# A change to a kernel

A Trainium2 kernel in Tile. Each change is traced through the code before it is run; then its result is given, and at the end why.

## The inputs

From the reference program:

~~~python
D_MODEL = 2048
BATCH = 1
SEQ = 256
DEPTH = 2
HEAD_DIM = 128
ROPE_THETA = 10000.0
GRID_W = 64
BLOCK = 128
EPS = 1e-6
NEG_INF = -1e30
A_HEADS = 4
A_KV = 2
A_WINDOW = 128
B_HEADS = 4
B_KV = 4
B_PATTERNS = ((128, 1), (512, 4), (2048, 16))
C_HEADS = 4
C_KV = 2
D_HEADS = 4
D_KV = 4
NA_ROWS = 8
NA_COLS = 16
MIXER_HEADS = ((A_HEADS, A_KV), (B_HEADS, B_KV), (C_HEADS, C_KV), (D_HEADS, D_KV))
N_BRANCH = 4
BRANCH_W = A_HEADS * HEAD_DIM
IN_COLS = sum((2 * h + 2 * kv) * HEAD_DIM for h, kv in MIXER_HEADS)
kernel_name = "hybrid_gated_parallel_mixers_encoder"
_drawn_inputs = setup_inputs
def setup_inputs(seed: int = 0) -> dict:
    key = jax.random.key(seed)
    ks = jax.random.split(key, 14)
    nrm = jax.random.normal
    f32 = jnp.float32
    return {
        "x": nrm(ks[0], (BATCH, SEQ, D_MODEL), f32),
        "c": nrm(ks[1], (BATCH, D_MODEL), f32),
        "norm_g": 1.0 + 0.02 * nrm(ks[2], (DEPTH, D_MODEL), f32),
        "w_ada": nrm(ks[3], (DEPTH, D_MODEL, 3 * D_MODEL), f32) * D_MODEL ** -0.5,
        "b_ada": 0.01 * nrm(ks[4], (DEPTH, 3 * D_MODEL), f32),
        "w_in": nrm(ks[5], (DEPTH, D_MODEL, IN_COLS), f32) * D_MODEL ** -0.5,
        "a_sink": nrm(ks[6], (DEPTH, A_HEADS), f32),
        "c_q_norm": 1.0 + 0.02 * nrm(ks[7], (DEPTH, HEAD_DIM), f32),
        "c_k_norm": 1.0 + 0.02 * nrm(ks[8], (DEPTH, HEAD_DIM), f32),
        "d_rel_bias": 0.1 * nrm(ks[9], (DEPTH, D_HEADS, 2 * NA_ROWS - 1, 2 * NA_COLS - 1), f32),
        "w_gate_merge": nrm(ks[10], (DEPTH, D_MODEL, N_BRANCH * D_MODEL), f32) * D_MODEL ** -0.5,
        "w_branch": nrm(ks[11], (DEPTH, N_BRANCH, BRANCH_W, D_MODEL), f32) * BRANCH_W ** -0.5,
        "w_out": nrm(ks[12], (DEPTH, D_MODEL, D_MODEL), f32) * D_MODEL ** -0.5,
        "final_g": 1.0 + 0.02 * nrm(ks[13], (D_MODEL,), f32),
    }
def setup_inputs(seed=0):
    import zlib
    import numpy as np
    out = dict(_drawn_inputs(seed))
    spreads = {}
    factors = {'norm_g': 4.406,
     'b_ada': 4.149,
     'a_sink': 8.0,
     'c_q_norm': 8.0,
     'c_k_norm': 8.0,
     'd_rel_bias': 5.105,
     'final_g': 2.791}
    for name, (base, spread) in spreads.items():
        noise = np.random.default_rng([zlib.crc32(name.encode()), seed]).standard_normal(out[name].shape)
        drawn = base * np.exp(spread * noise) if base else spread * noise
        out[name] = __import__('jax').numpy.asarray(drawn.astype(out[name].dtype))
    for name, factor in factors.items():
        out[name] = (out[name] * factor).astype(out[name].dtype)
    return out
~~~

## The kernel

This version passes the check below.

~~~python
import math
from contextlib import ExitStack
import numpy as np
import concourse.bass as bass
import concourse.tile as tile
from concourse import mybir
from concourse._compat import with_exitstack
F32 = mybir.dt.float32
F32R = mybir.dt.float32r
AF = mybir.ActivationFunctionType
ALU = mybir.AluOpType
AX = mybir.AxisListType
P = 128
DM = 2048
SEQ = 256
DEPTH = 2
HD = 128
NT = SEQ // P
KT = DM // P
CH = 512
NCH = DM // CH
EPS = 1e-6
NEG = -1e30
SCALE = HD ** -0.5
GRID_W = 64
NA_ROWS, NA_COLS = 8, 16
ADA_GROUPS = ((2, 3, 3, 4, 4), (4, 4, 4, 4))
START_ORDER = (0, 1, 2, 9, 8, 7, 6, 5, 4, 3, 13, 12, 11, 10)
BRANCHES = ((4, 2, 0), (4, 4, 3), (4, 2, 7), (4, 4, 10))
@with_exitstack
def trunk_kernel(ctx: ExitStack, tc: tile.TileContext, a, out):
    nc = tc.nc
    def pool(name, bufs, **kw):
        return ctx.enter_context(tc.tile_pool(name=name, bufs=bufs, **kw))
    PSUM = bass.MemoryType.PSUM
    const = pool("const", 1)
    wraw = pool("wraw", 3)
    wsp = pool("wsp", 3)
    big = pool("big", 1)
    adap = pool("adap", 2)
    qkp = pool("qkp", 2)
    one = pool("one", 1)
    two = pool("two", 2)
    sm = pool("sm", 4)
    ps_acc = pool("ps_acc", 4, space=PSUM)
    ps_s = pool("ps_s", 1, space=PSUM)
    ps_t = pool("ps_t", 2, space=PSUM)
    def load_const(name, shape, src):
        t = const.tile(shape, F32, name=name)
        nc.scalar.dma_start(t, src)
        return t
    ident = load_const("ident", [P, P], a["ident"])
    ones = const.tile([P, P], F32, name="ones")
    nc.gpsimd.memset(ones, 1.0)
    ccol = load_const("ccol", [P, KT], a["c"])
    csil = const.tile([P, KT], F32, name="csil")
    nc.scalar.activation(csil, ccol, AF.Silu)
    cb = const.tile([P, DM], F32, name="cb")
    crow = one.tile([1, DM], F32, name="gate")
    nc.sync.dma_start(crow, a["c_row"])
    for q in range(NCH):
        ps = ps_t.tile([P, 4, P], F32, name="T").rearrange("p a b -> p (a b)")
        nc.tensor.matmul(ps, ones[0:1, :], crow[:, q * CH:(q + 1) * CH], start=True, stop=True)
        nc.scalar.activation(cb[:, q * CH:(q + 1) * CH], ps, AF.Silu)
    def late_consts():
        return (load_const("rope1", [P, 2, NT, HD // 2], a["rope1"]),
                load_const("mask_a", [P, SEQ + P], a["mask_a"]), load_const("mask_b", [P, SEQ + P], a["mask_b"]))
    rope1 = mask_a = mask_b = None
    xscr = nc.dram_tensor("x_scratch", [NT, P, DM], F32, kind="Internal").ap()
    hold = []
    def load_w(src):
        raw = wraw.tile([P, 4, CH], F32, name="wr")
        tc.keep_in_program_order(nc.sync.dma_start(raw, src))
        if hold:
            hold[1] -= 1
            if hold[1] < 1:
                hold.clear()
        parts = []
        for h in range(2):
            hi = wsp.tile([P, 2, CH], F32R, name="wh", bufs=4)
            lo = wsp.tile([P, 2, CH], F32R, name="wl", bufs=4)
            r = raw[:, 2 * h:2 * h + 2, :]
            nc.scalar.copy(hi, r)
            if hold and (h or hold[1] < 2):
                with tc.issue_after(hold[0]):
                    nc.vector.tensor_sub(lo, r, hi.bitcast(F32))
            else:
                nc.vector.tensor_sub(lo, r, hi.bitcast(F32))
            parts += [(hi[:, 0, :], lo[:, 0, :]), (hi[:, 1, :], lo[:, 1, :])]
        return parts
    def split_to(dst_h, dst_l, src):
        nc.scalar.copy(dst_h, src)
        return nc.vector.tensor_sub(dst_l, src, dst_h.bitcast(F32))
    def mm3(ps, xh, xl, w, start, stop):
        wh, wl = w
        nc.tensor.matmul(ps, xh, wh, start=start, stop=False)
        nc.tensor.matmul(ps, xh, wl, start=False, stop=False)
        nc.tensor.matmul(ps, xl, wh, start=False, stop=stop)
    side = []
    def advance():
        while side:
            try:
                next(side[0])
                return
            except StopIteration:
                side.pop(0)
    def finish(done):
        while not done():
            advance()
    def dense(actT, srcs, skew=False):
        ps = [ps_acc.tile([P, CH], F32, name="acc") for _ in range(NT)]
        n = 4 * len(srcs)
        body = srcs[:2] if skew else srcs
        for kg, src in enumerate(body):
            w = load_w(src)
            background()
            for j in range(4):
                k = 4 * kg + j
                for t in range(NT):
                    mm3(ps[t], actT[t][0][:, k, :], actT[t][1][:, k, :], w[j], k == 0, k == n - 1)
            advance()
        if skew:
            w = load_w(srcs[2]) + load_w(srcs[3])
            for t in range(NT):
                for k in range(8, n):
                    mm3(ps[t], actT[t][0][:, k, :], actT[t][1][:, k, :], w[k - 8], False, k == n - 1)
        return ps
    def rsqrt(dst, src, n, mul):
        v = sm.tile([P, 8], F32, name="rs_v")[:, :n]
        nc.vector.tensor_scalar(v, src, mul, EPS, op0=ALU.mult, op1=ALU.add)
        s = sm.tile([P, 8], F32, name="rs_s")[:, :n]
        nc.scalar.activation(s, v, AF.Sqrt)
        y = sm.tile([P, 8], F32, name="rs_y")[:, :n]
        nc.vector.reciprocal(y, s)
        t = sm.tile([P, 8], F32, name="rs_t")[:, :n]
        nc.vector.tensor_mul(t, y, y)
        nc.vector.tensor_mul(t, t, v)
        nc.vector.tensor_scalar(t, t, -0.5, 1.5, op0=ALU.mult, op1=ALU.add)
        nc.vector.tensor_mul(dst, y, t)
    pending = []
    credit = [0.0, 0.0]
    def background():
        credit[0] += credit[1]
        while credit[0] >= 1.0:
            credit[0] -= 1.0
            if pending:
                pending.pop(0)()
    def ada_load(src, early=False):
        if early:
            raw = two.tile([P, 2048], F32, name="yT")
        else:
            raw = wraw.tile([P, 4, CH], F32, name="wr").rearrange("p a b -> p (a b)")
        tc.keep_in_program_order(nc.sync.dma_start(raw, src))
        return raw
    def ada_norm(l, early):
        shift = one.tile([P, KT], F32, name="shift", bufs=2)
        gs = one.tile([P, KT], F32, name="gs", bufs=2)
        bcol = one.tile([P, 2, KT], F32, name="bcol", bufs=2)
        nc.scalar.dma_start(bcol, a["b_cols"][l])
        g = one.tile([P, KT], F32, name="gcol", bufs=2)
        nc.scalar.dma_start(g, a["g_cols"][l])
        groups = []
        c0 = 0
        for m in ADA_GROUPS[l]:
            steps = []
            for i in range(2 * m):
                def step(i=i, m=m, c0=c0):
                    raw = ada_load(a["w_ada_n"][l, 2 * c0 + i], early and i % 2 == 0)
                    k = c0 + i // 2
                    nc.vector.scalar_tensor_tensor(raw, raw, 1.0, cb, op0=ALU.mult, op1=ALU.mult,
                                                   accum_out=(shift if i % 2 else gs)[:, k:k + 1])
                    if i == 2 * m - 1:
                        c = slice(c0, c0 + m)
                        nc.vector.tensor_add(gs[:, c], gs[:, c], bcol[:, 1, c])
                        nc.vector.scalar_tensor_tensor(gs[:, c], gs[:, c], 1.0, g[:, c], op0=ALU.add, op1=ALU.mult)
                        nc.vector.tensor_add(shift[:, c], shift[:, c], bcol[:, 0, c])
                steps.append(step)
            groups.append((c0, m, steps))
            c0 += m
        return gs, shift, groups
    def ada_gate(l):
        box = {}
        steps = []
        for q in range(NCH):
            for kb in range(4):
                def step(q=q, kb=kb):
                    if kb == 0:
                        if q:
                            total(q - 1)
                        else:
                            box["gate"] = one.tile([P, DM], F32, name="gate")
                            nc.scalar.dma_start(box["gate"], a["b_gate"][l:l + 1, :].to_broadcast([P, DM]))
                        acc = box["acc"] = adap.tile([P, CH], F32, name="ada_acc")
                    acc = box["acc"]
                    raw = ada_load(a["w_ada_g"][l, kb, q].rearrange("p a b -> p (a b)"), False)
                    for j in range(4):
                        k = 4 * kb + j
                        r = raw[:, j * CH:(j + 1) * CH]
                        if k == 0:
                            nc.vector.tensor_scalar(acc, r, csil[:, 0:1], None, op0=ALU.mult)
                        else:
                            nc.vector.scalar_tensor_tensor(acc, r, csil[:, k:k + 1], acc, op0=ALU.mult, op1=ALU.add)
                steps.append(step)
        def total(q):
            ps = ps_t.tile([P, 4, P], F32, name="T").rearrange("p a b -> p (a b)")
            nc.tensor.matmul(ps, ones, box["acc"], start=True, stop=True)
            g = box["gate"][:, q * CH:(q + 1) * CH]
            nc.vector.tensor_add(g, ps, g)
            if q == NCH - 1:
                box["done"] = True
        steps.append(lambda: total(NCH - 1))
        return box, steps
    def act_tiles():
        return [(big.tile([P, KT, P], F32R, name=f"aT_h{t}"), big.tile([P, KT, P], F32R, name=f"aT_l{t}"))
                for t in range(NT)]
    def normed(hT, x, rstd, gs, shift, c0, m, act):
        for t in range(NT):
            xn = two.tile([P, CH], F32, name="xn", tag="t2k", bufs=4)[:, :m * P]
            src = x[t][:, c0 * P:(c0 + m) * P]
            if act:
                nc.scalar.activation(xn, src, AF.Copy, scale=rstd[t])
            else:
                nc.vector.tensor_scalar(xn, src, rstd[t], None, op0=ALU.mult)
            ps = ps_t.tile([P, 4, P], F32, name="T")
            for j in range(m):
                nc.tensor.transpose(ps[:, j, :], xn[:, j * P:(j + 1) * P], ident)
            hf = two.tile([P, 4, P], F32, name="hf", tag="t2k", bufs=4)
            for j in range(m):
                k = c0 + j
                if act or j % 2:
                    nc.scalar.activation(hf[:, j, :], ps[:, j, :], AF.Identity, scale=gs[:, k:k + 1],
                                         bias=shift[:, k:k + 1])
                else:
                    nc.vector.tensor_scalar(hf[:, j, :], ps[:, j, :], gs[:, k:k + 1], shift[:, k:k + 1],
                                            op0=ALU.mult, op1=ALU.add)
            ins = split_to(hT[t][0][:, c0:c0 + m, :], hT[t][1][:, c0:c0 + m, :], hf[:, :m, :]).ins
            if not act and c0 == 0 and t == 0:
                hold[:] = [ins, 3]
    def rope(dst, src, t, nh):
        cos, sin = (rope1[:, i, t, None, :].to_broadcast([P, nh, HD // 2]) for i in range(2))
        t1 = two.tile([P, 4, HD], F32, name="rp1", tag="t2k", bufs=4)[:, :nh, :]
        t2 = two.tile([P, 4, HD], F32, name="rp2", tag="t2k", bufs=4)[:, :nh, :]
        lo, hi = slice(0, HD // 2), slice(HD // 2, HD)
        for d in (lo, hi):
            nc.vector.tensor_mul(t1[:, :, d], src[:, :, d], cos)
        nc.vector.tensor_mul(t2[:, :, lo], src[:, :, hi], sin)
        nc.vector.tensor_mul(t2[:, :, hi], src[:, :, lo], sin)
        nc.vector.tensor_sub(dst[:, :, lo], t1[:, :, lo], t2[:, :, lo])
        nc.vector.tensor_add(dst[:, :, hi], t1[:, :, hi], t2[:, :, hi])
    def axial_rope(dst, src, t, nh, tab):
        cos, sin = tab[:, 0, t, :], tab[:, 1, t, :]
        t1 = two.tile([P, 4, HD], F32, name="rp1", tag="t2k", bufs=4)[:, :nh, :]
        t2 = two.tile([P, 4, HD], F32, name="rp2", tag="t2k", bufs=4)[:, :nh, :]
        nc.vector.tensor_mul(t1, src, cos[:, None, :].to_broadcast([P, nh, HD]))
        e = HD // 4
        for b in range(2):
            for s in range(2):
                o = b * 2 * e
                d = slice(o + s * e, o + (s + 1) * e)
                f = slice(o + (1 - s) * e, o + (2 - s) * e)
                nc.vector.tensor_mul(t2[:, :, d], src[:, :, f], sin[:, None, d].to_broadcast([P, nh, e]))
        nc.vector.tensor_add(dst, t1, t2)
    def to_heads(dstT, src, t, nh):
        ps = ps_t.tile([P, 4, P], F32, name="T")
        for h in range(nh):
            nc.tensor.transpose(ps[:, h, :], src[:, h, :], ident)
        nc.scalar.copy(dstT[:, :, t * P:(t + 1) * P], ps[:, :nh, :])
    def head_norm(src, nh):
        ss = sm.tile([P, 8], F32, name="hn_ss")[:, :nh]
        junk = two.tile([P, CH], F32, name="hn_j", tag="t2k", bufs=4)[:, :HD]
        for h in range(nh):
            nc.scalar.activation(junk, src[:, h, :], AF.Square, accum_out=ss[:, h:h + 1])
        r = sm.tile([P, 8], F32, name="hn_r")[:, :nh]
        rsqrt(r, ss, nh, 1.0 / HD)
        return r
    def heads_state(nkv):
        return {
            "qT": qkp.tile([P, 4, SEQ], F32, name="qT"),
            "kT": qkp.tile([P, nkv, SEQ], F32, name=f"kT{nkv}", bufs=1),
            "v": qkp.tile([P, NT, nkv * HD], F32, name=f"v{nkv}", bufs=1),
            "sg": qkp.tile([P, NT, 4 * HD], F32, name="sg"),
        }
    def put_gate(st, src):
        for t in range(NT):
            nc.scalar.activation(st["sg"][:, t, :], src[t], AF.Silu)
    def put_v(st, src):
        for t in range(NT):
            w = src[t].shape[-1]
            nc.scalar.copy(st["v"][:, t, :w], src[t])
    def put_qk(n, dstT, src, nh, ctab, gi, in_sbuf):
        rots = []
        for t in range(NT):
            s = src[t].rearrange("p (h d) -> p h d", d=HD)
            if n == 3 and in_sbuf:
                rots.append(s)
                continue
            rot = two.tile([P, 4, HD], F32, name="rot", tag="t2k", bufs=4)[:, :nh, :]
            if n == 3:
                nc.scalar.copy(rot, s)
            elif n == 2:
                r = head_norm(s, nh)
                axial_rope(rot, s, t, nh, ctab[gi])
                nc.vector.tensor_mul(rot, rot, r[:, :, None].to_broadcast([P, nh, HD]))
            else:
                rope(rot, s, t, nh)
            rots.append(rot)
        def stages():
            for t in range(NT):
                to_heads(dstT[:, :nh, :], rots[t], t, nh)
            yield
        side.append(stages())
    def inproj(l, n, hT, ctab, given=None):
        nh, nkv, c0 = BRANCHES[n]
        st = given.pop("st", None) if given else None
        if st is None:
            st = heads_state(nkv)
        def chunk(c):
            if given and c in given:
                return given[c]
            return dense(hT, [a["w_in"][l - 1, kg, c0 + c] for kg in range(4)])
        put_gate(st, chunk(2 if nkv == 2 else 3))
        if nkv == 4:
            src = chunk(2)
            if src is not None:
                put_v(st, src)
        src = chunk(1)
        if nkv == 2:
            put_v(st, [s[:, 2 * HD:] for s in src])
        put_qk(n, st["kT"], [s[:, :nkv * HD] for s in src], nkv, ctab, 1, bool(given))
        put_qk(n, st["qT"], chunk(0), nh, ctab, 0, bool(given))
        return st
    def start(x, stats, ada, hT):
        gs, shift, groups = ada
        sa, sb = heads_state(2), heads_state(4)
        S = ps_s.tile([P, 2, NT, SEQ], F32, name="S").rearrange("p a t k -> p a (t k)")
        res = [[S[:, t, :] for t in range(NT)], [ps_acc.tile([P, CH], F32, name="acc") for _ in range(NT)]]
        pc = [one.tile([P, 2, NT, CH], F32, name=nm) for nm in ("gate", "dbias")]
        flat = lambda x: x.rearrange("p a b -> p (a b)").rearrange("p (a b) -> p a b", a=NT)
        part = {2: sa["sg"], 6: sb["sg"], 5: sb["v"], 4: flat(sb["kT"]), 3: flat(sb["qT"]),
                10: pc[0][:, 0], 11: pc[0][:, 1], 12: pc[1][:, 0], 13: pc[1][:, 1]}
        late = {}
        units = [0, [], []]
        anchor = [None]
        def weight():
            i = units[0]
            if i % 4 == 0 and i:
                units[1] = load_w(a["w_start"][i // 4])
            units[0] += 1
            return units[1][i % 4]
        def chunk(c, k0, m):
            w = [weight() for _ in range(m)]
            if c < 2:
                for j in range(m):
                    for t in range(NT):
                        mm3(res[c][t], hT[t][0][:, k0 + j, :], hT[t][1][:, k0 + j, :], w[j],
                            k0 + j == 0, k0 + j == KT - 1)
                return
            if c in (7, 8, 9) and not late:
                pq = two.tile([P, 2, NT, CH], F32, name="yT")
                late.update({9: pq[:, 0], 8: pq[:, 1], 7: two.tile([P, NT, CH], F32, name="pr")})
                part.update(late)
            for t in range(NT):
                ps = ps_acc.tile([P, CH], F32, name="acc")
                for j in range(m):
                    mm3(ps, hT[t][0][:, k0 + j, :], hT[t][1][:, k0 + j, :], w[j], j == 0, j == m - 1)
                dst = part[c][:, t, :]
                if k0 == 0:
                    anchor[0] = nc.scalar.copy(dst, ps).ins
                else:
                    nc.vector.tensor_add(dst, ps, dst)
        for s in groups[0][2]:
            s()
        units[1] = load_w(a["w_start"][0])
        rstd = [inv_rms(ss, inv_rms_head(ss)) for ss in stats]
        for g, (k0, m, _) in enumerate(groups):
            normed(hT, x, rstd, gs, shift, k0, m, True)
            if g + 1 == len(groups):
                break
            steps = list(groups[g + 1][2])
            n, done = len(steps), 0
            for i, c in enumerate(START_ORDER):
                while done < min(n, -(-(i + 1) * n // 12)):
                    steps[done]()
                    done += 1
                chunk(c, k0, m)
        for c in START_ORDER[:3]:
            chunk(c, k0, m)
        def rest():
            for c in START_ORDER[3:]:
                chunk(c, k0, m)
                advance()
        tiles = lambda x: [x[:, t, :] for t in range(NT)]
        A = {"st": sa, 0: res[0], 1: res[1], 2: tiles(part[2])}
        B = {"st": sb, 0: tiles(part[3]), 1: tiles(part[4]), 2: None, 3: tiles(part[6])}
        C = {i: tiles(part[7 + i]) for i in range(3)}
        D = {i: tiles(part[10 + i]) for i in range(4)}
        return A, B, C, D, rest, anchor[0]
    def attention(n, st, dbias, sink, out):
        nkv = BRANCHES[n][1]
        heads = [[(2 * hp + j, 2 * hp + j if nkv == 4 else hp) for j in range(2)] for hp in range(2)]
        prs, rds = [], []
        for hp in range(2):
            S = ps_s.tile([P, 2, NT, SEQ], F32, name="S")
            for j, (h, kv) in enumerate(heads[hp]):
                for t in range(NT):
                    nc.tensor.matmul(S[:, j, t, :], st["qT"][:, h, t * P:(t + 1) * P], st["kT"][:, kv, :],
                                     start=True, stop=True)
            mx = sm.tile([P, 2, NT], F32, name="mx")
            nm = sm.tile([P, 2, NT], F32, name="nm")
            pr = two.tile([P, 2, NT, SEQ], F32, name="pr")
            if n == 2:
                nc.vector.tensor_reduce(mx, S, axis=AX.X, op=ALU.max)
                nc.vector.tensor_scalar(nm, mx, -SCALE, None, op0=ALU.mult)
                src, sc = S, SCALE
            else:
                if n == 3:
                    nc.vector.scalar_tensor_tensor(pr.rearrange("p h t k -> p (h t k)"),
                                                   S.rearrange("p h t k -> p (h t k)"), SCALE,
                                                   dbias[:, 2 * hp:2 * hp + 2].rearrange("p h t k -> p (h t k)"),
                                                   op0=ALU.mult, op1=ALU.add)
                else:
                    m = mask_a if n == 0 else mask_b
                    for t in range(NT):
                        bias = m[:, None, (1 - t) * P:(1 - t) * P + SEQ].to_broadcast([P, 2, SEQ])
                        nc.vector.scalar_tensor_tensor(pr[:, :, t, :], S[:, :, t, :], SCALE, bias,
                                                       op0=ALU.mult, op1=ALU.add)
                nc.vector.tensor_reduce(mx, pr, axis=AX.X, op=ALU.max)
                if n == 0:
                    sk = sink[:, 2 * hp:2 * hp + 2, None].to_broadcast([P, 2, NT])
                    nc.vector.tensor_max(mx, mx, sk)
                nc.vector.tensor_scalar(nm, mx, -1.0, None, op0=ALU.mult)
                src, sc = pr, 1.0
            den = sm.tile([P, 2, NT], F32, name="den")
            for j in range(2):
                for t in range(NT):
                    nc.scalar.activation(pr[:, j, t, :], src[:, j, t, :], AF.Exp, bias=nm[:, j, t:t + 1], scale=sc,
                                         accum_out=den[:, j, t:t + 1])
            if n == 0:
                es = sm.tile([P, 2, NT], F32, name="es")
                nc.vector.tensor_add(es, sk, nm)
                nc.scalar.activation(es, es, AF.Exp)
                nc.vector.tensor_add(den, den, es)
            rd = sm.tile([P, 2, NT], F32, name="rd")
            nc.vector.reciprocal(rd, den)
            prs.append(pr)
            rds.append(rd)
            yield
        for hp in range(2):
            pTs = []
            for j in range(2):
                pp = ps_t.tile([P, 4, P], F32, name="T")
                for t in range(NT):
                    for kt in range(NT):
                        nc.tensor.transpose(pp[:, 2 * t + kt, :], prs[hp][:, j, t, kt * P:(kt + 1) * P], ident)
                pT = two.tile([P, 4, P], F32, name="pT")
                nc.scalar.copy(pT, pp)
                pTs.append(pT)
            yield
            O = ps_t.tile([P, 4, P], F32, name="T")
            for j, (h, kv) in enumerate(heads[hp]):
                for t in range(NT):
                    for kt in range(NT):
                        nc.tensor.matmul(O[:, 2 * j + t, :], pTs[j][:, 2 * t + kt, :],
                                         st["v"][:, kt, kv * HD:(kv + 1) * HD],
                                         start=kt == 0, stop=kt == NT - 1)
            for j, (h, kv) in enumerate(heads[hp]):
                for t in range(NT):
                    y = st["sg"][:, t, h * HD:(h + 1) * HD]
                    nc.vector.scalar_tensor_tensor(y, O[:, 2 * j + t, :], rds[hp][:, j, t:t + 1], y,
                                                   op0=ALU.mult, op1=ALU.mult)
            yield
        yt = two.tile([P, NT, 2, 4, P], F32R, name="yT")
        for t in range(NT):
            ps = ps_t.tile([P, 4, P], F32, name="T")
            for h in range(4):
                nc.tensor.transpose(ps[:, h, :], st["sg"][:, t, h * HD:(h + 1) * HD], ident)
            split_to(yt[:, t, 0], yt[:, t, 1], ps)
        out[n] = [(yt[:, t, 0], yt[:, t, 1]) for t in range(NT)]
        yield
    def merge(l, n, hT, yT, M):
        for q in range(NCH):
            g = dense(hT, [a["w_gate_merge"][l, kg, 4 * n + q] for kg in range(4)])
            sig = []
            for t in range(NT):
                s = M[t][:, q * CH:(q + 1) * CH] if n == 0 else two.tile([P, CH], F32, name="sig", tag="t2k", bufs=4)
                nc.scalar.activation(s, g[t], AF.Sigmoid)
                sig.append(s)
            pj = dense(yT, [a["w_branch"][l, n, q]])
            for t in range(NT):
                m = M[t][:, q * CH:(q + 1) * CH]
                if n == 0:
                    nc.vector.tensor_mul(m, pj[t], m)
                else:
                    tmp = two.tile([P, CH], F32, name="mtmp", tag="t2k", bufs=4)
                    nc.vector.tensor_mul(tmp, pj[t], sig[t])
                    nc.vector.tensor_add(m, m, tmp)
    def c_tables(l):
        tabs = []
        ropea = two.tile([P, 2, NT, HD], F32, name="ropea", tag="t2k", bufs=4)
        nc.scalar.dma_start(ropea, a["ropea"])
        gains = two.tile([P, 2, HD], F32, name="gains", tag="t2k", bufs=4)
        for gi, name in enumerate(("c_q_norm", "c_k_norm")):
            g = gains[:, gi, :]
            nc.scalar.dma_start(g, a[name][l:l + 1, :].to_broadcast([P, HD]))
            tab = one.tile([P, 2, NT, HD], F32, name=f"ctab{gi}")
            nc.gpsimd.tensor_mul(tab[:, 0], ropea[:, 0], g[:, None, :].to_broadcast([P, NT, HD]))
            for b in range(2):
                for s in range(2):
                    d = slice(64 * b + 32 * s, 64 * b + 32 * s + 32)
                    f = slice(64 * b + 32 * (1 - s), 64 * b + 32 * (1 - s) + 32)
                    nc.gpsimd.tensor_mul(tab[:, 1, :, d], ropea[:, 1, :, d],
                                         g[:, None, f].to_broadcast([P, NT, 32]))
            tabs.append(tab)
        return tabs
    x, rstd = [], []
    for t in range(NT):
        xt = big.tile([P, DM], F32, name=f"xm{t}")
        nc.sync.dma_start(xt, a["x"][t * P:(t + 1) * P, :])
        x.append(xt)
    def square(ss, xc, q):
        junk = two.tile([P, CH], F32, name="pr")
        nc.scalar.activation(junk, xc, AF.Square, accum_out=ss[:, q:q + 1])
    def inv_rms_head(ss):
        tot = sm.tile([P, 1], F32, name="sst")
        nc.vector.tensor_reduce(tot, ss[:, :NCH - 1], axis=AX.X, op=ALU.add)
        nc.vector.tensor_scalar(tot, tot, 1.0 / DM, EPS, op0=ALU.mult, op1=ALU.add)
        return tot
    def inv_rms(ss, head):
        ir = sm.tile([P, 8], F32, name="ir")
        s, v, y, t, r = (ir[:, i:i + 1] for i in range(5))
        nc.scalar.activation(s, ss[:, NCH - 1:NCH], AF.Sqrt, scale=1.0 / DM, bias=head)
        nc.vector.scalar_tensor_tensor(v, ss[:, NCH - 1:NCH], 1.0 / DM, head, op0=ALU.mult, op1=ALU.add)
        nc.vector.reciprocal(y, s)
        nc.vector.scalar_tensor_tensor(t, y, y, v, op0=ALU.mult, op1=ALU.mult)
        nc.vector.tensor_scalar(t, t, -0.5, 1.5, op0=ALU.mult, op1=ALU.add)
        nc.vector.tensor_mul(r, y, t)
        return r
    def layer_consts(l):
        sink = one.tile([P, 4], F32, name="sink", bufs=2)
        nc.scalar.dma_start(sink, a["a_sink"][l:l + 1, :].to_broadcast([P, 4]))
        return c_tables(l), sink
    def load_bias(l):
        dbias = one.tile([P, 4, NT, SEQ], F32, name="dbias")
        nc.scalar.dma_start(dbias, a["d_bias"][l])
        return dbias
    stats = []
    for t in range(NT):
        ss = sm.tile([P, 8], F32, name="ss")
        for q in range(NCH):
            square(ss, x[t][:, q * CH:(q + 1) * CH], q)
        stats.append(ss)
    ada = ada_norm(0, True)
    for l in range(DEPTH):
        hT = act_tiles()
        if l == 0:
            A, B, C, D, rest, anchor = start(x, stats, ada, hT)
            with tc.issue_after(anchor):
                rope1, mask_a, mask_b = late_consts()
                ctab, sink = layer_consts(l)
                nxt = ada_norm(1, False)
            norm_steps = [s for g in nxt[2] for s in g[2]]
            gate_box, steps = ada_gate(l)
            pending.extend(norm_steps[:24] + steps + norm_steps[24:])
            credit[1] = 0.56
        else:
            gs, shift, groups = ada
            for c0, m, _ in groups:
                normed(hT, x, rstd, gs, shift, c0, m, False)
            ctab, sink = layer_consts(l)
            gate_box, steps = ada_gate(l)
            pending.extend(steps)
            credit[:] = [-1.0, 0.2]
            A = B = C = D = None
        yT = {}
        def attend(n, st, dbias=None):
            side.append(attention(n, st, dbias, sink, yT))
        def merged(n):
            finish(lambda: n in yT)
            merge(l, n, hT, yT.pop(n), M)
        attend(0, inproj(l, 0, hT, ctab, A))
        if l == 0:
            rest()
            finish(lambda: 0 in yT)
            stc = inproj(l, 2, hT, ctab, C)
        attend(1, inproj(l, 1, hT, ctab, B))
        M = [big.tile([P, DM], F32, name=f"xm{t}") for t in range(NT)]
        merged(0)
        attend(2, stc if l == 0 else inproj(l, 2, hT, ctab))
        finish(lambda: 1 in yT)
        if l == 0:
            st = inproj(l, 3, hT, ctab, D)
            dbias = load_bias(l)
            attend(3, st, dbias)
            merged(1)
        else:
            merged(1)
            dbias = load_bias(l)
            attend(3, inproj(l, 3, hT, ctab), dbias)
        merged(2)
        merged(3)
        while "done" not in gate_box:
            pending.pop(0)()
        gate = gate_box["gate"]
        if l == 0:
            ada = nxt
        mT = act_tiles()
        for q in range(NCH):
            for t in range(NT):
                ps = ps_t.tile([P, 4, P], F32, name="T")
                for j in range(4):
                    o = (4 * q + j) * P
                    nc.tensor.transpose(ps[:, j, :], M[t][:, o:o + P], ident)
                c = slice(4 * q, 4 * q + 4)
                split_to(mT[t][0][:, c, :], mT[t][1][:, c, :], ps)
        xold = a["x"].rearrange("(t p) d -> t p d", p=P) if l == 0 else xscr
        x = [big.tile([P, DM], F32, name=f"xm{t}") for t in range(NT)]
        last = l + 1 == DEPTH
        if last:
            fg = one.tile([P, DM], F32, name="dbias")
            nc.scalar.dma_start(fg, a["final_g"].to_broadcast([P, DM]))
        ss = [sm.tile([P, 8], F32, name="ss") for _ in range(NT)]
        rstd, head = [None] * NT, [None] * NT
        for q in range(NCH):
            while q == NCH - 1 and pending:
                pending.pop(0)()
            c = slice(q * CH, (q + 1) * CH)
            xr = []
            for t in range(NT):
                r = two.tile([P, CH], F32, name="pT")
                nc.scalar.dma_start(r, xold[t, :, c])
                xr.append(r)
            ps = dense(mT, [a["w_out"][l, kg, q] for kg in range(4)], skew=q == NCH - 1)
            for t in range(NT):
                tmp = two.tile([P, CH], F32, name="mtmp", tag="t2k", bufs=4)
                nc.vector.tensor_mul(tmp, ps[t], gate[:, c])
                nc.vector.tensor_add(x[t][:, c], tmp, xr[t])
                square(ss[t], x[t][:, c], q)
                if not last:
                    nc.scalar.dma_start(xscr[t, :, c], x[t][:, c])
                if q == 0 and t == 0:
                    pre = sm.tile([P, 1], F32, name="pre")
                    nc.scalar.activation(pre, ss[0][:, 0:1], AF.Sqrt)
                if q == NCH - 2:
                    head[t] = inv_rms_head(ss[t])
                if q == NCH - 1:
                    rstd[t] = inv_rms(ss[t], head[t])
                if last:
                    nc.vector.tensor_mul(x[t][:, c], x[t][:, c], fg[:, c])
                if last and q == NCH - 1:
                    for h in range(NCH):
                        c = slice(h * CH, (h + 1) * CH)
                        nc.vector.tensor_scalar(x[t][:, c], x[t][:, c], rstd[t], None, op0=ALU.mult)
                        (nc.sync if h % 2 else nc.scalar).dma_start(out[t * P:(t + 1) * P, c], x[t][:, c])
def _rope_tables(pos, dim):
    inv = np.float32(10000.0) ** (-np.arange(0, dim, 2, dtype=np.float32) / np.float32(dim))
    ang = pos.astype(np.float32)[:, None] * inv[None, :].astype(np.float32)
    ang = np.concatenate([ang, ang], axis=-1)
    sin = np.sin(ang)
    sin[:, :dim // 2] *= -1.0
    return np.cos(ang).astype(np.float32), sin.astype(np.float32)
def _tokens(tab):
    return np.ascontiguousarray(np.swapaxes(tab.reshape(NT, P, *tab.shape[1:]), 0, 1))
def _constants():
    pos = np.arange(SEQ)
    c1, s1 = _rope_tables(pos, HD)
    cr, sr = _rope_tables(pos // GRID_W, HD // 2)
    cc, sc = _rope_tables(pos % GRID_W, HD // 2)
    ca, sa = np.concatenate([cr, cc], -1), np.concatenate([sr, sc], -1)
    d = np.abs(np.arange(P)[:, None] + P - np.arange(SEQ + P)[None, :])
    mask_a = np.where(d <= 128, 0.0, NEG).astype(np.float32)
    count = np.zeros(d.shape, np.int64)
    for window, dil in ((128, 1), (512, 4), (2048, 16)):
        count += (d % dil == 0) & (d // dil <= (window // 2) // dil)
    mask_b = np.where(count > 0, np.log(np.maximum(count, 1)), NEG).astype(np.float32)
    return {
        "ident": np.eye(P, dtype=np.float32),
        "rope1": np.ascontiguousarray(np.stack([_tokens(c1), _tokens(s1)], 1)[..., HD // 2:]),
        "ropea": np.ascontiguousarray(np.stack([_tokens(ca), _tokens(sa)], 1)),
        "mask_a": mask_a,
        "mask_b": mask_b,
    }
def _blocks(w):
    *lead, K, N = w.shape
    n = len(lead)
    w = w.reshape(*lead, K // 512, 4, P, N // CH, CH)
    return np.ascontiguousarray(w.transpose(*range(n), n, n + 3, n + 2, n + 1, n + 4))
def _ada_norm_blocks(w):
    wt = np.swapaxes(w[:, :, :2 * DM].reshape(-1, DM, 2, KT, P)[:, :, ::-1], 1, -1)
    return np.ascontiguousarray(wt.transpose(0, 3, 2, 1, 4)).reshape(-1, 2 * KT, P, DM)
def _start_blocks(w):
    w = w.reshape(KT, P, -1, CH)
    parts, k0 = [], 0
    for m in ADA_GROUPS[0]:
        parts += [w[k, :, c] for c in START_ORDER for k in range(k0, k0 + m)]
        k0 += m
    return np.ascontiguousarray(np.stack(parts).reshape(-1, 4, P, CH).transpose(0, 2, 1, 3))
def _columns(v):
    return np.ascontiguousarray(np.swapaxes(v.reshape(*v.shape[:-1], KT, P), -1, -2))
def _d_bias(rel):
    rows = SEQ // GRID_W
    kr, kc = min(NA_ROWS, rows), min(NA_COLS, GRID_W)
    r, col = np.arange(rows), np.arange(GRID_W)
    start = np.clip(r - kr // 2, 0, rows - kr)
    assert kr == rows and not start.any()
    cs = np.clip(col - kc // 2, 0, GRID_W - kc)
    mask = (col[None, :] >= cs[:, None]) & (col[None, :] < cs[:, None] + kc)
    dr = r[None, :] - r[:, None] + NA_ROWS - 1
    dc = np.clip(col[None, :] - col[:, None], -(NA_COLS - 1), NA_COLS - 1) + NA_COLS - 1
    b = rel[:, :, dr[:, None, :, None], dc[None, :, None, :]]
    b = np.where(mask[None, None, None, :, None, :], b, np.float32(NEG))
    L, H = rel.shape[:2]
    b = b.reshape(L, H, NT, P, SEQ).astype(np.float32)
    return np.ascontiguousarray(b.transpose(0, 3, 1, 2, 4))
def kernel(**inputs):
    import concourse.bacc as _bacc
    from concourse.bass_utils import run_bass_kernel_spmd as _run
    i = {k: np.asarray(v) for k, v in inputs.items()}
    L = i["norm_g"].shape[0]
    b_ada = i["b_ada"].reshape(L, 3, DM)
    arrays = {
        "x": np.ascontiguousarray(i["x"].reshape(SEQ, DM)),
        "c_row": np.ascontiguousarray(i["c"].reshape(1, DM)),
        "c": _columns(i["c"].reshape(DM)),
        "g_cols": _columns(i["norm_g"]),
        "b_cols": np.ascontiguousarray(np.swapaxes(_columns(b_ada[:, :2]), 1, 2)),
        "b_gate": np.ascontiguousarray(b_ada[:, 2]),
        "w_ada_n": _ada_norm_blocks(i["w_ada"]),
        "w_ada_g": _blocks(i["w_ada"][:, :, 2 * DM:]),
        "w_start": _start_blocks(i["w_in"][0]),
        "w_in": _blocks(i["w_in"][1:]),
        "w_gate_merge": _blocks(i["w_gate_merge"]),
        "w_branch": _blocks(i["w_branch"])[:, :, 0],
        "w_out": _blocks(i["w_out"]),
        "a_sink": np.ascontiguousarray(i["a_sink"]),
        "c_q_norm": np.ascontiguousarray(i["c_q_norm"]),
        "c_k_norm": np.ascontiguousarray(i["c_k_norm"]),
        "d_bias": _d_bias(i["d_rel_bias"]),
        "final_g": np.ascontiguousarray(i["final_g"].reshape(1, DM)),
        **_constants(),
    }
    nc = _bacc.Bacc("TRN2", target_bir_lowering=False, num_devices=1)
    aps, feed = {}, {}
    for name, arr in arrays.items():
        feed[f"in_{name}"] = arr
        aps[name] = nc.dram_tensor(f"in_{name}", arr.shape, mybir.dt.from_np(arr.dtype), kind="ExternalInput").ap()
    out = nc.dram_tensor("out_0", (SEQ, DM), F32, kind="ExternalOutput").ap()
    with tile.TileContext(nc) as tc:
        trunk_kernel(tc, aps, out)
    r = _run(nc, [feed], core_ids=[0])
    return np.asarray(r.results[0]["out_0"]).reshape(1, SEQ, DM)
~~~

## The check

Each version is built for the chip and then run in the instruction-level simulator with its race detector on. The run must end, and the outputs must be finite and agree with the reference within bounds. A version can fail by a data race, a semaphore race, a deadlock, NaN or inf, wrong values, a read of memory that it has not written, or a refusal by the build. The simulator fills memory that was never written with NaN and refuses most reads of bytes that still belong to an earlier tile. Tile gives a tile its slot at its first write; tiles of one tag take their slots in the order in which the code first writes them, while other ready work may be reordered; a deadlock over slots is found when the kernel is built.

## Change 1, to the kernel above

~~~diff
--- before.py
+++ after.py
@@ -260,11 +260,25 @@
                 f = slice(o + (1 - s) * e, o + (2 - s) * e)
                 nc.vector.tensor_mul(t2[:, :, d], src[:, :, f], sin[:, None, d].to_broadcast([P, nh, e]))
         nc.vector.tensor_add(dst, t1, t2)
-    def to_heads(dstT, src, t, nh):
-        ps = ps_t.tile([P, 4, P], F32, name="T")
-        for h in range(nh):
-            nc.tensor.transpose(ps[:, h, :], src[:, h, :], ident)
-        nc.scalar.copy(dstT[:, :, t * P:(t + 1) * P], ps[:, :nh, :])
+    turns = [0]
+    def turn(srcs):
+        ms = [math.prod(src.shape[1:]) // P for src in srcs]
+        n = sum(ms)
+        tw = two.tile([P, 4, 8, 32], F32, name="tw")
+        tw = tw.rearrange("p j b r -> p (j b r)")[:, :4 * n * 32].rearrange("p (j b r) -> p j b r", j=4, b=n)
+        b = 0
+        for m, src in zip(ms, srcs):
+            nc.vector.transpose(tw[:, :, b:b + m, :].rearrange("p j b r -> p b j r"), src)
+            b += m
+        turns[0] += 1
+        sc = nc.dram_tensor(f"turn_{turns[0]}", [P, 4 * n * 32], F32, kind="Internal").ap()
+        nc.sync.dma_start(sc, tw.rearrange("p j b r -> p (j b r)"))
+        return sc.rearrange("(i c) (j b r) -> j c i (b r)", i=4, j=4, r=32)
+    def turned(dst, back, b0=0):
+        m = dst.shape[2]
+        for j in range(4):
+            nc.sync.dma_start(dst[32 * j:32 * j + 32].rearrange("p i b r -> p i (b r)"),
+                                back[j][:, :, 32 * b0:32 * (b0 + m)])
     def head_norm(src, nh):
         ss = sm.tile([P, 8], F32, name="hn_ss")[:, :nh]
         junk = two.tile([P, CH], F32, name="hn_j", tag="t2k", bufs=4)[:, :HD]
@@ -276,39 +290,42 @@
     def heads_state(nkv):
         return {
             "qT": qkp.tile([P, 4, SEQ], F32, name="qT"),
-            "kT": qkp.tile([P, nkv, SEQ], F32, name=f"kT{nkv}", bufs=1),
+            "kT": qkp.tile([P, 4, NT * nkv, 32], F32, name=f"kT{nkv}", bufs=1),
             "v": qkp.tile([P, NT, nkv * HD], F32, name=f"v{nkv}", bufs=1),
             "sg": qkp.tile([P, NT, 4 * HD], F32, name="sg"),
         }
     def put_gate(st, src):
         for t in range(NT):
             nc.scalar.activation(st["sg"][:, t, :], src[t], AF.Silu)
+        st["gate"] = turn([st["sg"][:, :, h * HD:(h + 1) * HD] for h in range(4)])
     def put_v(st, src):
         for t in range(NT):
             w = src[t].shape[-1]
             nc.scalar.copy(st["v"][:, t, :w], src[t])
-    def put_qk(n, dstT, src, nh, ctab, gi, in_sbuf):
+    def put_qk(n, dstT, src, nh, ctab, gi):
         rots = []
         for t in range(NT):
             s = src[t].rearrange("p (h d) -> p h d", d=HD)
-            if n == 3 and in_sbuf:
+            if n == 3:
                 rots.append(s)
                 continue
             rot = two.tile([P, 4, HD], F32, name="rot", tag="t2k", bufs=4)[:, :nh, :]
-            if n == 3:
-                nc.scalar.copy(rot, s)
-            elif n == 2:
+            if n == 2:
                 r = head_norm(s, nh)
                 axial_rope(rot, s, t, nh, ctab[gi])
                 nc.vector.tensor_mul(rot, rot, r[:, :, None].to_broadcast([P, nh, HD]))
             else:
                 rope(rot, s, t, nh)
             rots.append(rot)
-        def stages():
+        back = turn(rots)
+        if gi:
+            turned(dstT, back)
+        else:
+            raw = two.tile([P, 4, 8, 32], F32, name="pT")
+            turned(raw, back)
             for t in range(NT):
-                to_heads(dstT[:, :nh, :], rots[t], t, nh)
-            yield
-        side.append(stages())
+                nc.scalar.copy(dstT[:, :, t * P:(t + 1) * P].rearrange("p h (i r) -> p h i r", i=4),
+                               raw[:, :, 4 * t:4 * t + 4, :].rearrange("p i h r -> p h i r"))
     def inproj(l, n, hT, ctab, given=None):
         nh, nkv, c0 = BRANCHES[n]
         st = given.pop("st", None) if given else None
@@ -326,8 +343,8 @@
         src = chunk(1)
         if nkv == 2:
             put_v(st, [s[:, 2 * HD:] for s in src])
-        put_qk(n, st["kT"], [s[:, :nkv * HD] for s in src], nkv, ctab, 1, bool(given))
-        put_qk(n, st["qT"], chunk(0), nh, ctab, 0, bool(given))
+        put_qk(n, st["kT"], [s[:, :nkv * HD] for s in src], nkv, ctab, 1)
+        put_qk(n, st["qT"], chunk(0), nh, ctab, 0)
         return st
     def start(x, stats, ada, hT):
         gs, shift, groups = ada
@@ -336,7 +353,8 @@
         res = [[S[:, t, :] for t in range(NT)], [ps_acc.tile([P, CH], F32, name="acc") for _ in range(NT)]]
         pc = [one.tile([P, 2, NT, CH], F32, name=nm) for nm in ("gate", "dbias")]
         flat = lambda x: x.rearrange("p a b -> p (a b)").rearrange("p (a b) -> p a b", a=NT)
-        part = {2: sa["sg"], 6: sb["sg"], 5: sb["v"], 4: flat(sb["kT"]), 3: flat(sb["qT"]),
+        flatk = lambda x: flat(x.rearrange("p i b r -> p i (b r)"))
+        part = {2: sa["sg"], 6: sb["sg"], 5: sb["v"], 4: flatk(sb["kT"]), 3: flat(sb["qT"]),
                 10: pc[0][:, 0], 11: pc[0][:, 1], 12: pc[1][:, 0], 13: pc[1][:, 1]}
         late = {}
         units = [0, [], []]
@@ -385,10 +403,12 @@
                 chunk(c, k0, m)
         for c in START_ORDER[:3]:
             chunk(c, k0, m)
-        def rest():
+        def rest(then):
             for c in START_ORDER[3:]:
                 chunk(c, k0, m)
                 advance()
+                if c == 7:
+                    then()
         tiles = lambda x: [x[:, t, :] for t in range(NT)]
         A = {"st": sa, 0: res[0], 1: res[1], 2: tiles(part[2])}
         B = {"st": sb, 0: tiles(part[3]), 1: tiles(part[4]), 2: None, 3: tiles(part[6])}
@@ -398,12 +418,16 @@
     def attention(n, st, dbias, sink, out):
         nkv = BRANCHES[n][1]
         heads = [[(2 * hp + j, 2 * hp + j if nkv == 4 else hp) for j in range(2)] for hp in range(2)]
-        prs, rds = [], []
+        pTs = []
+        yield
+        yield
         for hp in range(2):
             S = ps_s.tile([P, 2, NT, SEQ], F32, name="S")
             for j, (h, kv) in enumerate(heads[hp]):
                 for t in range(NT):
-                    nc.tensor.matmul(S[:, j, t, :], st["qT"][:, h, t * P:(t + 1) * P], st["kT"][:, kv, :],
+                    nc.tensor.matmul(S[:, j, t, :].rearrange("p (s i r) -> p s i r", s=NT, i=4),
+                                     st["qT"][:, h, t * P:(t + 1) * P],
+                                     st["kT"].rearrange("p i (s k) r -> p s k i r", s=NT)[:, :, kv],
                                      start=True, stop=True)
             mx = sm.tile([P, 2, NT], F32, name="mx")
             nm = sm.tile([P, 2, NT], F32, name="nm")
@@ -442,41 +466,32 @@
                 nc.vector.tensor_add(den, den, es)
             rd = sm.tile([P, 2, NT], F32, name="rd")
             nc.vector.reciprocal(rd, den)
-            prs.append(pr)
-            rds.append(rd)
+            for j in range(2):
+                for t in range(NT):
+                    nc.vector.tensor_scalar(pr[:, j, t, :], pr[:, j, t, :], rd[:, j, t:t + 1], None, op0=ALU.mult)
+            pT = two.tile([P, 4, 8, 32], F32, name="pT")
+            turned(pT, turn([pr.rearrange("p j t k -> p (j t k)")]))
+            pTs.append(pT)
             yield
+        yt = two.tile([P, NT, 2, 4, P], F32R, name="yT")
+        yield
         for hp in range(2):
-            pTs = []
-            for j in range(2):
-                pp = ps_t.tile([P, 4, P], F32, name="T")
-                for t in range(NT):
-                    for kt in range(NT):
-                        nc.tensor.transpose(pp[:, 2 * t + kt, :], prs[hp][:, j, t, kt * P:(kt + 1) * P], ident)
-                pT = two.tile([P, 4, P], F32, name="pT")
-                nc.scalar.copy(pT, pp)
-                pTs.append(pT)
-            yield
+            g = two.tile([P, 4, 4, 32], F32, name="gT", bufs=1)
+            turned(g, st["gate"], 4 * hp)
             O = ps_t.tile([P, 4, P], F32, name="T")
             for j, (h, kv) in enumerate(heads[hp]):
-                for t in range(NT):
-                    for kt in range(NT):
-                        nc.tensor.matmul(O[:, 2 * j + t, :], pTs[j][:, 2 * t + kt, :],
-                                         st["v"][:, kt, kv * HD:(kv + 1) * HD],
-                                         start=kt == 0, stop=kt == NT - 1)
-            for j, (h, kv) in enumerate(heads[hp]):
-                for t in range(NT):
-                    y = st["sg"][:, t, h * HD:(h + 1) * HD]
-                    nc.vector.scalar_tensor_tensor(y, O[:, 2 * j + t, :], rds[hp][:, j, t:t + 1], y,
-                                                   op0=ALU.mult, op1=ALU.mult)
+                p = pTs[hp].rearrange("p i (b s) r -> p s b i r", s=NT)
+                for kt in range(NT):
+                    nc.tensor.matmul(O[:, 2 * j:2 * j + 2, :].rearrange("p t (i r) -> p t i r", i=4),
+                                     st["v"][:, kt, kv * HD:(kv + 1) * HD], p[:, kt, 2 * j:2 * j + 2],
+                                     start=kt == 0, stop=kt == NT - 1)
+            y = two.tile([P, 4, P], F32, name="y", tag="t2k", bufs=4)
+            nc.vector.tensor_mul(y.rearrange("p b (i r) -> p b i r", i=4),
+                                 O.rearrange("p b (i r) -> p b i r", i=4), g.rearrange("p i b r -> p b i r"))
+            hi, lo = (yt[:, :, i, 2 * hp:2 * hp + 2, :].rearrange("p t h q -> p h t q") for i in range(2))
+            split_to(hi, lo, y.rearrange("p (h t) q -> p h t q", h=2))
             yield
-        yt = two.tile([P, NT, 2, 4, P], F32R, name="yT")
-        for t in range(NT):
-            ps = ps_t.tile([P, 4, P], F32, name="T")
-            for h in range(4):
-                nc.tensor.transpose(ps[:, h, :], st["sg"][:, t, h * HD:(h + 1) * HD], ident)
-            split_to(yt[:, t, 0], yt[:, t, 1], ps)
         out[n] = [(yt[:, t, 0], yt[:, t, 1]) for t in range(NT)]
-        yield
     def merge(l, n, hT, yT, M):
         for q in range(NCH):
             g = dense(hT, [a["w_gate_merge"][l, kg, 4 * n + q] for kg in range(4)])
@@ -579,13 +594,13 @@
             merge(l, n, hT, yT.pop(n), M)
         attend(0, inproj(l, 0, hT, ctab, A))
         if l == 0:
-            rest()
+            stc = []
+            rest(lambda: stc.append(inproj(l, 2, hT, ctab, C)))
             finish(lambda: 0 in yT)
-            stc = inproj(l, 2, hT, ctab, C)
         attend(1, inproj(l, 1, hT, ctab, B))
         M = [big.tile([P, DM], F32, name=f"xm{t}") for t in range(NT)]
         merged(0)
-        attend(2, stc if l == 0 else inproj(l, 2, hT, ctab))
+        attend(2, stc[0] if l == 0 else inproj(l, 2, hT, ctab))
         finish(lambda: 1 in yT)
         if l == 0:
             st = inproj(l, 3, hT, ctab, D)
@@ -738,7 +753,7 @@
         "final_g": np.ascontiguousarray(i["final_g"].reshape(1, DM)),
         **_constants(),
     }
-    nc = _bacc.Bacc("TRN2", target_bir_lowering=False, num_devices=1)
+    nc = _bacc.Bacc("TRN2", target_bir_lowering=False, num_devices=1, dynamic_dma_scratch_size=1024)
     aps, feed = {}, {}
     for name, arr in arrays.items():
         feed[f"in_{name}"] = arr
~~~

### Trace

1. Hunks.
 - `to_heads` becomes `turn`/`turned`: a Vector 32×32 block transpose into tag `tw` (pool `two`), a sync DMA to a new Internal DRAM tensor, then four sync DMAs back.
 - `heads_state`: `kT` becomes `[P, 4, NT*nkv, 32]`.
 - `put_gate` turns the gate at once; `put_qk` turns at once and no longer uses `side`; `raw` takes tag `pT`.
 - `inproj` drops an argument; `start` adds `flatk`.
 - `rest(then)` runs C's `inproj` after chunk 7.
 - `attention` is rewritten: new `kT` view, `pr` scaled by `rd`, `pT` of 4 KiB, `gT`, `y` in `t2k`, output already transposed.
 - `dynamic_dma_scratch_size=1024`.

2. Does `turn` plus `turned` give a full 128×128 transpose? The Trainium skill's Vector engine page says that this transpose works only within 32×32 blocks. So `tw[32i+c, j, b, r] = src[32i+r, b, 32j+c]`. The output view `p b j r` walks b, j, r, the order of the source's 128-wide blocks. `sc` is viewed as `(i c) (j b r) -> j c i (b r)`, and `turned` writes `dst[32j+c, i, b, r]`. That is feature 32j+c for token 32i+r. First trip (i=j=0), middle (i=1, j=2: token 32+r, feature 64+c) and last (i=j=3: token 96+r, feature 96+c) all land right.

3. Do sizes agree? `kT` has `shape[2]` 4 or 8, equal to n. For the gate, four sources of `[P,2,128]` give n=8, b=2h+t. For `pr`, one `[P,1024]` source gives m=8. With `b0=4*hp` and m=4, columns 0..127 or 128..255 of 256 are read. No index leaves its tensor.

4. Is `kT` read right? b = t·nkv + kv, and `"p i (s k) r -> p s k i r"[:, :, kv]` gives s, i, r, so the key is 128s+32i+r. The output view `(s i r)` puts it in the natural column, where masks and `dbias` expect it. N=256 in one 2 KiB bank: `S[:, j]` is 512 fp32, and t=0 and t=1 share it, each a single finished matmul. A `start` there clears bits, not data, as the PSUM page of the Trainium skill states, so t=0's scores stay.

5. Is q right? `raw` has b=4t+h; the copy takes `4*t:4*t+4` as h and writes `(i r)` at `t*P`. Correct for t=0 and t=1.

6. The value product: `pr` column j·512+t·256+kt·128 gives b=4j+2t+kt. `"p i (b s) r -> p s b i r"` with s=2 makes kt the inner index and b=2j+t. The slice `2*j:2*j+2` gives both t. `v` as stationary operand gives O partition = head feature, columns (t, query). Group j=0 stops at kt=1 before j=1 starts in that bank, so no partial sum is open when bits are cleared.

7. Normalising: `rd` is multiplied into `pr` after the exponentials and before `turn`, per query partition, and `den` is complete by then, with the sink term for n=0. The gate `g` has b=2(h−2hp)+t, the same as y's 2j+t. `yt[:, :, i, 2hp:2hp+2, :]` is permuted to h, t, q, matching y as `(h t) q`. `out[n]` gives `[d, h, token]`, the layout `dense` consumes. Both hp write disjoint heads, so every byte of `yt` is written.

8. Is C ready when `then` runs? `START_ORDER[3:]` begins 9, 8, 7; part 9 is the gate, 8 is k and v, 7 is q. All last contributions precede `if c == 7`. `stc[0]` is filled before `attend(2)`.

9. Can slots deadlock around that move? By hand for A and C:
 - `sg` (2 slots: A, B): C's write needs A's `sg`, whose last reader is now A's gate `turn`. Free early.
 - `pr` (2): part 7 and A hp0. A hp0 is last read by its own `turn`, so hp1 can follow.
 - `pT` (2): A hp0, C's `raw`, then A hp1. `raw` is freed by the copy to C's `qT`, which needs A's `qT`, which needs A's hp1 score matmuls. Those need `S` from hp0 and not A's hp1 `pT`. The chain ends.
 - `kT2`: C's DMA waits on the same hp1 matmuls. `v2`: C's copy waits on A's O matmuls, which need both `pT`s.
 - `yT` (2): part 8/9 holds one until C's `put_v`; A's `yt` takes the other. No cycle.
 - `tw` (2): each is freed by its DMA to DRAM, which waits on no slot.

10. Does the sync queue close a cycle? C's `kT` reload may stand before weight loads. What it waits for, A's hp1 scores, needs `qT`, `kT` and `S`, and no later sync DMA. Even a strict order on that queue drains. `load_w` and `ada_load` transfers alone carry `keep_in_program_order`; how far that reaches is not in the printed lines.

11. `t2k` (4): at t=1, rot0, rp1, rp2, rot1 are live, exactly four; `hn_j` is freed by the squares. The rots die at `turn`. `y` dies at its split.

12. Space. Added: `tw` 2×4096, `pT` 2×2048 more, `gT` 2048: 14336 bytes. Old total: const 13440, wraw 24576, wsp 32768, big 49152, adap 4096, qkp 28672, one 21184, two 36864, `sm` about 1.4–2 KiB: about 212100–212700 of about 212800. The scratch falls from 16384 to 1024, freeing 15360, more than 14336. New: about 226400–227000 of about 228200. No printed DMA is issued from gpsimd, so the smaller ring is not exercised; whether the builder has a minimum is not shown.

13. DRAM round trip. The DMA page says the same queue does not order a dependent read. `sc` is a tensor handed to Tile, whose tracking inserts the wait, as for `xscr`; each call has its own `turn_{n}`, so there is no reuse hazard.

14. Legality. For n=3 at l=1 the source is PSUM: Vector reads it, one tensor input, fp32, output to SBUF. The k and q accumulators are freed by `turn`. Operands have at most three free dims: `y`/O/g as b, i, r; splits as h, t, q. Transpose operand ranks differ (`[P,m,128]` or `[P,1024]` against `[P,m,4,32]`); element counts and block order agree, but the Trainium skill does not say whether the builder demands equal shapes.

15. Generator flow: two bare yields, two hp, one, two, then `out[n]` set before StopIteration. `advance` catches it and `finish` sees the entry. In `rest`, 11 advances cover all 8 trips. `part[4]` through `flatk` is `[P,2,512]`; B's rope reads it before `turned` overwrites that tile, a tracked order.

16. No fault followed to failure. The riskiest new access is A's hp1 `pT` behind C's `raw`; the score matmuls not needing `pT` close it. The remaining doubt is a refusal over the transpose views or the scratch size, then an unforeseen slot cycle. The forecast is that the version should pass.

Verdict before the run: it passes the check (chance of passing: 76 in 100).

### Result

The version deadlocked.

~~~text
DeadlockException: Deadlock detected!
Tile gate_7606 (needed by I-7607, InstDMACopy from kernel.py::192) is waiting for a slot of tag 'gate' (without tag= or offset=, a tile's tag is its name) of pool 'one' (bufs=1); all of that tag's slots are held by gate_4948.
Tile dbias_12956 (needed by I-12957, InstDMACopy from kernel.py::635) is waiting for a slot of tag 'dbias' (without tag= or offset=, a tile's tag is its name) of pool 'one' (bufs=1); all of that tag's slots are held by dbias_10737.
Tile pT_6618 (needed by I-6619, InstDMACopy from kernel.py::645) is waiting for a slot of tag 'pT' (without tag= or offset=, a tile's tag is its name) of pool 'two' (bufs=2); all of that tag's slots are held by pT_6453, pT_6455.
Tile yT_4443 (needed by I-4493, InstTensorCopy from kernel.py::92) is waiting for a slot of tag 'yT' (without tag= or offset=, a tile's tag is its name) of pool 'two' (bufs=2); all of that tag's slots are held by yT_3207, yT_4082.
Tile mtmp_4586 (needed by I-4587, InstTensorTensor from kernel.py::510) is waiting for a slot of tag 't2k' of pool 'two' (bufs=4); all of that tag's slots are held by sig_4546, sig_4548, y_4491, y_4542.
Tile acc_4740 (needed by I-4755, InstMatmult from kernel.py::96) is waiting for a slot of tag 'acc' (without tag= or offset=, a tile's tag is its name) of pool 'ps_acc' (bufs=4); all of that tag's slots are held by acc_4550, acc_4551, acc_4592, acc_4593.
Tile wh_4823 (needed by I-4825, InstTensorCopy from kernel.py::83) is waiting for a slot of tag 'wh' (without tag= or offset=, a tile's tag is its name) of pool 'wsp' (bufs=4); all of that tag's slots are held by wh_4744, wh_4748, wh_4789, wh_4793.
Tile wr_4938 (needed by I-4939, InstDMACopy from kernel.py::73) is waiting for a slot of tag 'wr' (without tag= or offset=, a tile's tag is its name) of pool 'wraw' (bufs=3); all of that tag's slots are held by wr_4821, wr_4858, wr_4898.
[cut]
~~~

## Trying a fix

`yT_4443` is the `yt` of D's attention in layer 0. Its first write is the split in `split_to`, and the holders are likely B's `yT_3207`, still read by `merged(1)`, and C's `yT_4082`, waiting for `merged(2)`. Advancing inside `merged(1)`, D creates `y_4491` and `y_4542`, which die only at those splits. With `sig_4546` and `sig_4548` they fill the four `t2k` slots. `mtmp_4586` therefore waits, so `merged(1)` never releases B's `yT`: a cycle. The `acc`, `wh` and `wr` lines follow; the message is cut. The line that set it off puts `y` in `t2k`. One repair is to keep the product out of the merge's slots. `O` in PSUM can hold it; a separate 2 KiB SBUF tile may exceed the space.

~~~diff
--- before.py
+++ after.py
@@ -486,9 +486,8 @@
                                      st["v"][:, kt, kv * HD:(kv + 1) * HD], p[:, kt, 2 * j:2 * j + 2],
                                      start=kt == 0, stop=kt == NT - 1)
-            y = two.tile([P, 4, P], F32, name="y", tag="t2k", bufs=4)
-            nc.vector.tensor_mul(y.rearrange("p b (i r) -> p b i r", i=4),
-                                 O.rearrange("p b (i r) -> p b i r", i=4), g.rearrange("p i b r -> p b i r"))
+            ob = O.rearrange("p b (i r) -> p b i r", i=4)
+            nc.vector.tensor_mul(ob, ob, g.rearrange("p i b r -> p b i r"))
             hi, lo = (yt[:, :, i, 2 * hp:2 * hp + 2, :].rearrange("p t h q -> p h t q") for i in range(2))
-            split_to(hi, lo, y.rearrange("p (h t) q -> p h t q", h=2))
+            split_to(hi, lo, O.rearrange("p (h t) q -> p h t q", h=2))
             yield
         out[n] = [(yt[:, t, 0], yt[:, t, 1]) for t in range(NT)]
~~~

Waiting for `yT` now costs D its two `T` slots and no `t2k` slot, so `merged(1)` gets `mtmp` and ends. The kernel before the change likewise let two `T` tiles wait for `yt`. The next `T` user, `total`, comes in `merged(2)`, after B's tile is free. The in-place product is fp32 with one PSUM input, and no SBUF is added. What remains is wrong values from the block transposes, or a later fault that this deadlock hid. Chance of passing: 82 in 100.

The patched version passed the check.

The run confirms that moving the product from `t2k` into `O` breaks the cycle; the patched version was not run on a chip. The patch cures the fault for the check. It takes back none of the transposes and adds no SBUF. A blocked split now holds `ps_t` slots, which `merged(1)` does not use. Another place to mend, which was not run, is the order: `merged(1)` before `attend(3, st, dbias)` in layer 0, at the price of their overlap.

## Why change 1 failed

The first half of the rule comes from the description of the check: a tile takes its slot at its first write. It keeps that slot until its last use; the message names the tiles that hold each slot. An intermediate that waits for its consumer's destination must therefore not hold slots that the holder of that destination still needs. Before the change the gated product stayed in `st["sg"]` and `yt` was written last, so a blocked split held nothing the merge wanted.

On a chip. The build stops while the instructions are being ordered, so no program exists and nothing reaches a chip.

The trace in hindsight. Step 11 closed with "`y` dies at its split" and never asked what the split needs. Its destination is `yt = two.tile([P, NT, 2, 4, P], F32R, name="yT")`, a tag of two slots. Step 9 ran slots by hand only for A and C around the moved `inproj`, and step 16 relied on that.

No step ran `merged(1)` with `attend(3, st, dbias)` already queued, although step 15 had counted the generator's yields. With five advances for each `q` of `merge`, that count, taken for C and then for D, would have put both of D's `y` writes just before the two `sig` tiles of `q` = 2. With B and C holding both `yT` slots, the sum 2 + 2 + 1 against `bufs=4` would have shown the cycle.

Step 16's ranking of a refusal as the main doubt was also misplaced.

To carry over. When a change puts an intermediate into a tag shared with other code that runs interleaved with it, count that tag's slots at the moment the intermediate's consumer is blocked on its own destination slot, for every set of phases that overlap.
